# A change to a kernel

A Trainium2 kernel in raw Bass for eight cores. Each change is traced through the code before it is run; then its result is given, and at the end why.

## The inputs

From the reference program:

~~~python
D_MODEL = 1024
BATCH = 1
SEQ = 2048
DEPTH = 1
D_MIX = D_MODEL
D_CONV = D_MIX // 2
CONV_KERNEL = 31
D_GLA_V = D_MIX - D_CONV
D_GLA_K = D_GLA_V // 2
GLA_HEADS = 4
HEAD_K = D_GLA_K // GLA_HEADS
HEAD_V = D_GLA_V // GLA_HEADS
GATE_RANK = 16
GATE_TAU = 16.0
CHUNK = 64
D_FF = ((8 * D_MODEL + 3 * 256 - 1) // (3 * 256)) * 256
D_IN = 2 * D_CONV + 2 * D_GLA_K + 2 * D_GLA_V + GATE_RANK
EPS = 1e-6
kernel_name = "hybrid_conv_gla_adaln_block"
_drawn_inputs = setup_inputs
def setup_inputs(seed: int = 0) -> dict:
    key = jax.random.key(seed)
    ks = jax.random.split(key, 20)
    f32 = jnp.float32
    def nrm(k, shape, scale):
        return jax.random.normal(k, shape, f32) * scale
    return {
        "x": nrm(ks[0], (BATCH, SEQ, D_MODEL), 1.0),
        "c": nrm(ks[1], (BATCH, D_MODEL), 1.0),
        "w_ada": nrm(ks[2], (DEPTH, D_MODEL, 6 * D_MODEL), D_MODEL ** -0.5),
        "b_ada": nrm(ks[3], (DEPTH, 6 * D_MODEL), 0.02),
        "g_mix": 1.0 + nrm(ks[4], (DEPTH, D_MODEL), 0.02),
        "w_in": nrm(ks[5], (DEPTH, D_MODEL, D_IN), D_MODEL ** -0.5),
        "conv_w": nrm(ks[6], (DEPTH, CONV_KERNEL, D_CONV), CONV_KERNEL ** -0.5),
        "conv_b": nrm(ks[7], (DEPTH, D_CONV), 0.02),
        "ln_g": 1.0 + nrm(ks[8], (DEPTH, D_CONV), 0.02),
        "ln_b": nrm(ks[9], (DEPTH, D_CONV), 0.02),
        "w_a2": nrm(ks[10], (DEPTH, GATE_RANK, D_GLA_K), GATE_RANK ** -0.5),
        "b_a2": nrm(ks[11], (DEPTH, D_GLA_K), 0.02),
        "gla_norm_g": 1.0 + nrm(ks[12], (DEPTH, HEAD_V), 0.02),
        "w_out": nrm(ks[13], (DEPTH, D_MIX, D_MODEL), D_MIX ** -0.5),
        "g_ffn": 1.0 + nrm(ks[14], (DEPTH, D_MODEL), 0.02),
        "w_ffn_in": nrm(ks[15], (DEPTH, D_MODEL, 2 * D_FF), D_MODEL ** -0.5),
        "w_ffn_out": nrm(ks[16], (DEPTH, D_FF, D_MODEL), D_FF ** -0.5),
        "w_ada_final": nrm(ks[17], (D_MODEL, 2 * D_MODEL), D_MODEL ** -0.5),
        "b_ada_final": nrm(ks[18], (2 * D_MODEL,), 0.02),
        "g_final": 1.0 + nrm(ks[19], (D_MODEL,), 0.02),
    }
def setup_inputs(seed=0):
    import zlib
    import numpy as np
    out = dict(_drawn_inputs(seed))
    spreads = {}
    factors = {'g_mix': 4.868,
     'conv_b': 48.919,
     'ln_g': 64.0,
     'ln_b': 64.0,
     'b_a2': 8.0,
     'gla_norm_g': 8.0,
     'g_ffn': 15.584,
     'g_final': 9.499,
     'b_ada_final': 3.147}
    for name, (base, spread) in spreads.items():
        noise = np.random.default_rng([zlib.crc32(name.encode()), seed]).standard_normal(out[name].shape)
        drawn = base * np.exp(spread * noise) if base else spread * noise
        out[name] = __import__('jax').numpy.asarray(drawn.astype(out[name].dtype))
    for name, factor in factors.items():
        out[name] = (out[name] * factor).astype(out[name].dtype)
    return out
~~~

## The kernel

This version passes the check below. Parts that the changes do not touch are left out, as marked.

~~~python
from contextlib import ExitStack
import numpy as np
import concourse.bass as bass
from concourse import mybir
ALU = mybir.AluOpType
ACT = mybir.ActivationFunctionType
F32 = mybir.dt.float32
F32R = mybir.dt.float32r
U8 = mybir.dt.uint8
CORES = 8
P = 128
EPS = 1e-6
GATE_TAU = 16.0
C = 128
LEVELS = [64, 32, 16, 8, 4, 2, 1]
T, D = 2048, 1024
OWN = T // CORES
NCH = OWN // C
TAPS, DC = 31, 512
HALO = TAPS - 1
TH = HALO + OWN
KD = D // P
CT = DC // P
RANK, DK = 16, 256
KT = DK // P
HV, DV = 512, 128
# ... lines 27 to 30 left out
PT = (T - OWN) // P
KA = RANK + DK
A = KT * NCH
W = 1024
RAW = 5
SPLIT = 6
# ... lines 37 to 39 left out
L = range(len(LEVELS))
# ... lines 41 to 44 left out
FIRST = (["a", "k0", "k1", "q0", "q1"] + [f"{s}{j}" for j in range(CT) for s in ("cg", "cv")]
         + [f"v{i}" for i in range(4)])
EARLIER = [n for i in range(PT + 1) for n in [f"xt{i}"] * (i < PT) + [f"xn{i - 1}"] * (i > 0)]
GATES = [f"og{j}" for j in range(CT)]
WOUT = [f"wo{k}" for k in range(KD)]
FFN = [f"{s}{f}" for f in range(FT) for s in ("ga", "up", "dn")]
STREAM = FIRST + EARLIER + GATES + WOUT + FFN
LAG = 2
# ... lines 53 to 57 left out
    USED += ([f"ga{_f}", f"up{_f}"] if _f < FT else []) + ([f"dn{_f - 1}"] if _f else [])
# ... lines 59 to 68 stand in the diff
         + [(PLACE[f"xn{i}"] + RAW, s) for i in sorted(BESIDE_TILE) for s in BESIDE_TILE[i]]
         + [(PLACE["ga0"], s) for s in BESIDE_OUT]
         + [(PLACE[f"dn{f}"] + 3 + RAW, s) for f in sorted(BESIDE_FFN) for s in BESIDE_FFN[f]])
SUMS = [s for _, s in FREED]
# ... lines 73 to 84 stand in the diff
COL, NCOL = {}, 0
# ... lines 86 to 88 left out
class Line:
    def __init__(self, sem, names):
        self.sem, self.names, self.next = sem, list(names), 0
        self.at = {n: i + 1 for i, n in enumerate(self.names)}
    def done(self, instruction, name):
        assert self.names[self.next] == name, (self.names[self.next], name)
        self.next = (self.next + 1) % len(self.names)
        instruction.then_inc(self.sem, 1)
    def wait(self, engine, name, unit=0):
        value = unit * len(self.names) + self.at[name]
        if value > 0:
            engine.wait_ge(self.sem, value)
def build_program():
# ... lines 102 to 122 left out
    d_cw = dram("cw", [CT, P, W])
    d_u = dram("u_rows", [CT, P, TH + 1], kind="Internal")
# ... lines 125 to 132 left out
    with ExitStack() as ctx:
        def sem(name):
            return ctx.enter_context(nc.semaphore(name))
# ... lines 136 to 144 left out
            def restart(self, at=0):
                self.next = self.base + at
                return self
            def put(self, name, shape, dtype=F32):
                size = int(np.prod(shape)) * (1 if dtype == U8 else 4)
                t = nc.alloc_sbuf_tensor_at(name, [P, *shape], dtype, offset=base + self.next)
                self.next += (size + 31) // 32 * 32
                assert self.next <= self.limit, (name, self.next, self.limit)
                return t
# ... lines 154 to 156 left out
        ones = r.put("ones", [P])
# ... lines 158 to 160 left out
        valid = r.put("valid_sb", [PT])
        eps = r.put("eps", [1])
        cact = r.put("cact", [KD])
        mods = {name: r.put(name, [KD]) for name in ("m_sh1", "m_sc1", "m_sh2", "m_sc2", "gain1", "gain2")}
        e_ssq = r.put("e_ssq", [PT])
        e_rstd = r.put("e_rstd", [PT])
# ... lines 167 to 169 left out
        raw = Region(RAW * W * 4).put("raw", [RAW, W])
        hi = Region(SPLIT * W * 4).put("hi", [SPLIT, W], F32R)
        lo = Region(SPLIT * W * 4).put("lo", [SPLIT, W], F32R)
# ... lines 173 to 187 left out
        cb = r_xo.put("cb", [KA])
        e_at = r_xo.put("e_at", [C])
        e_la = r_xo.put("e_la", [2, DK])
        e_tmp = r_xo.put("e_tmp", [DK])
        e_ksum = r_xo.put("e_ksum", [DK])
# ... lines 193 to 197 left out
        u4 = [r_wka.put("u4a", [PARTS, TH - 2])]
        cw = [r_wka.put("cwa", [PARTS * GROUPS, STEP])]
        e_ka = r_wka.restart().put("e_ka", [2, KA])
        e_dec = r_wka.put("e_dec", [2, DK])
        e_hi = r_wka.put("e_hi", [2, DK], F32R)
        e_lo = r_wka.put("e_lo", [2, DK], F32R)
        sq = r_wka.restart().put("sq", [D])
# ... lines 205 to 213 left out
        r_lq = Region(28 * 1024)
        lev = r_lq.put("lev", [len(LEVELS), A * C])
        ql = r_lq.put("ql", [len(LEVELS), A, 2, C // 2])
# ... lines 217 to 229 stand in the diff
        r_g = Region(6 * A * C * 4)
        g_la = r_g.put("g_la", [A * C])
# ... lines 232 to 235 left out
        g_ecum = r_g.put("g_ecum", [A * C])
# ... lines 237 to 252 left out
        r_u = Region(CT * (TH + 1 + OWN) * 4)
# ... lines 254 to 259 stand in the diff
        la_lo = r_m.restart().put("la_lo", [2, DK], F32R)
        sog = r_m.restart().put("sog", [CT, OWN])
        r_s = Region(2 * OWN * 4)
        xrs = r_s.put("xrs", [TH])
        la_hi = r_s.restart().put("la_hi", [2, DK], F32R)
# ... lines 265 to 267 left out
        bank = [ctx.enter_context(nc.psum_tensor(f"bank{b}", [P, NM], F32)) for b in range(8)]
# ... lines 269 to 283 left out
        loaded = [sem(f"loaded{s}") for s in range(RAW)]
        ada0_in = [sem(f"ada0_in{s}") for s in range(SLOTS0)]
# ... lines 286 to 293 stand in the diff
        set_a = Line(sem("set_a"), ["cact", "later", "upto", "ones"])
        zero_p = Line(sem("zero_p"), ["u", "qd", "st", "ql"])
# ... lines 296 to 298 left out
        gain_v = Line(sem("gain_v"), ["sc1", "gain1"] + [f"sh1-{b}" for b in range(KD // 2)] + ["sh_bc", "cb", "sh2", "sc2", "gain2"])
# ... lines 300 to 305 left out
        wk_v = Line(sem("wk_v"), [f"lo{k}" for k in range(KD)])
        cb_p = Line(sem("cb_p"), ["cb"])
# ... lines 308 to 310 left out
        proj_v = Line(sem("proj_v"), [s + str(j) for j in range(CT) for s in ("uh", "cv")])
        og_a = Line(sem("og_a"), GATES)
        conv_p = Line(sem("conv_p"), [f"c{j}" for j in range(CT)])
        conv_a = Line(sem("conv_a"), [f"c{j}" for j in range(CT)])
        gl_p = Line(sem("gl_p"), ["z", "kn"] + [f"lev{l}" for l in L] + ["diag0", "diag1"])
        gl_a = Line(sem("gl_a"), ["abs", "exp", "ln", "qb0", "qb1", "ecum"] + [f"kdec{a}" for a in range(A)]
                    + ["lexp0", "lexp1", "kn"])
        gl_v = Line(sem("gl_v"), ["min", "la"] + [f"cum{a}" for a in range(A)]
# ... lines 319 to 325 stand in the diff
        e_e, e_aT, e_h, e_gh = sem("e_exp"), sem("e_aT"), sem("e_kdhi"), sem("e_gatehi")
        ev_g = Line(sem("ev_g"), ["min", "la"])
# ... lines 328 to 334 stand in the diff
                     + [n for m in LATE[3:] for n in [f"{m}-lo"] + [f"{m}-{h}" for h in range(2)]] + ["gf"])
        row_a = Line(sem("row_a"), LATE[3:])
        ln_p = Line(sem("ln_p"), ["mean", "v"])
        ln_v = Line(sem("ln_v"), ["c01", "c23", "sum"] + [f"d{j}" for j in range(CT)] + ["q01", "q23", "squares"]
# ... lines 339 to 342 left out
        s_a = Line(sem("s_a"), [f"t{k}" for k in range(KD)]
                   + ["s", "sq0", "sq1", "ln0", "rstd0", "ln1", "rstd1", "hi0", "hi1"])
        s_v = Line(sem("s_v"), [f"mt{k}" for k in range(KD)] + ["s1"]
                   + [f"{s}{n}" for n in range(NCH) for s in ("g", "sog", "y", "lo")])
        QUARTER = [(n, h) for n in range(NCH) for h in range(2)]
# ... lines 348 to 368 left out
        def through(engine, name):
            engine.wait_ge(used, RELEASED[name])
# ... lines 371 to 379 left out
        def _(sp):
            def stream(name):
# ... lines 382 to 384 left out
                sp.dma_start(raw[:, n % RAW], source(name)).then_inc(loaded[n % RAW], 16)
            def matrices(s):
                m, k = SUMS[s]
                if s >= 2:
# ... lines 389 to 412 stand in the diff
# ... lines 413 to 428 left out
            sp.dma_start(wka[:], d_wka).then_inc(wka_in, 16)
            for s in range(2):
                matrices(s)
# ... lines 432 to 445 stand in the diff
# ... lines 446 to 454 left out
        def _(pool):
            zero_p.done(pool.memset(u[:, :, TH:TH + 1], 0.0), "u")
            zero_p.done(pool.memset(qd[:], 0.0), "qd")
            xn_p.wait(pool, "ss3")
# ... lines 459 to 479 stand in the diff
                    if j:
                        pool.wait_ge(es_p, j)
                    pool.tensor_tensor(e_ksum[:], e_ksum[:], e_dec[:, j % 2], ALU.add).then_inc(es_p, 1)
# ... lines 483 to 490 left out
        def _(act):
            def first_part(name):
# ... lines 493 to 496 left out
                act.activation(hi[:, n % SPLIT], raw[:, n % RAW], ACT.Copy).then_inc(split_hi, 1)
            def earlier_rstd(i, part):
# ... lines 499 to 510 stand in the diff
                    e_sq.wait(act, "ln", i)
                    e_sq.done(act.activation(e_rstd[:, i:i + 1], e_rstd[:, i:i + 1], ACT.Exp, scale=-0.5), "rstd")
# ... lines 513 to 566 left out
            def own_levels(part):
                ls = slice(0, 4) if part == 0 else slice(4, len(LEVELS))
                gl_v.wait(act, f"subk{3 if part == 0 else L[-1]}")
                gl_a.done(act.activation(lev[:, ls], lev[:, ls], ACT.Exp), f"lexp{part}")
# ... lines 571 to 613 left out
            def earlier_gate(i):
                act.wait_ge(ep_z, i + 1)
                if i:
                    ev_g.wait(act, "la", i - 1)
                e_g.done(act.activation(e_tmp[:], bank[i % 2][:, 0:DK], ACT.Abs), "abs")
                e_g.wait(act, "abs", i)
                e_g.done(act.activation(e_tmp[:], e_tmp[:], ACT.Exp, scale=-1.0), "exp")
                e_g.wait(act, "exp", i)
                e_g.done(act.activation(e_tmp[:], e_tmp[:], ACT.Ln, bias=ones[:, 0:1]), "ln")
# ... lines 623 to 641 left out
            for part in range(2):
                earlier_rstd(0, part)
            for i in range(PT + LAG):
# ... lines 645 to 652 stand in the diff
# ... lines 653 to 656 left out
                if 1 <= i <= PT:
                    ev_g.wait(act, "la", j)
                    if j >= 2:
                        act.wait_ge(ep_r, j)
# ... lines 661 to 667 stand in the diff
                    act.wait_ge(ep_t, i + 1)
                    set_v.wait(act, "eaT")
# ... lines 670 to 675 stand in the diff
                        act.wait_ge(ev_lo, j - 1)
                        act.wait_ge(es_p, j - 1)
                    act.activation(e_dec[:, j % 2], bank[2][:, 0:DK], ACT.Exp).then_inc(e_e, 1)
# ... lines 679 to 699 left out
            def own_gate_out(j):
                through(act, f"og{j}")
                og_a.done(act.activation(sog[:, j], bank[j % 2][:, 0:OWN], ACT.Silu), f"og{j}")
# ... lines 703 to 706 left out
            s_p.wait(act, "ksum")
            through(act, f"xt{PT - 1}")
# ... lines 709 to 716 stand in the diff
            first_part("wo3")
            ln_v.wait(act, f"lo{CT - 1}")
# ... lines 719 to 725 stand in the diff
                first_part(f"wo{n + 4}")
# ... lines 727 to 774 left out
        def _(dve):
            def second_part(name):
                n = PLACE[name]
                dve.wait_ge(split_hi, n + 1)
                dve.tensor_tensor(lo[:, n % SPLIT], raw[:, n % RAW], hi[:, n % SPLIT].bitcast(F32),
                                  ALU.subtract).then_inc(split_lo, 1)
# ... lines 781 to 815 left out
                gain_v.done(dve.tensor_tensor(mods["m_sh1"][:, 2 * b:2 * b + 2], bank[1 + b][:, 0:2],
                                              vecs[:, COL["sh1"] + 2 * b:COL["sh1"] + 2 * b + 2], ALU.add), f"sh1-{b}")
# ... lines 818 to 820 left out
            for k in range(KD):
                h_a.wait(dve, f"hi{k}")
                gain_v.wait(dve, f"sh1-{k // 2}")
                h_v.done(dve.scalar_tensor_tensor(h_lo[:, k], xo[:, k], mods["m_sh1"][:, k:k + 1], h_hi[:, k].bitcast(F32),
                                                  ALU.add, ALU.subtract), f"lo{k}")
                if k % 2 and k // 2 + 2 < KD // 2:
                    own_shift(k // 2 + 2)
                if k == 1:
# ... lines 829 to 837 stand in the diff
            def fold(k0, k1):
                for k in range(k0, k1):
                    wk_a.wait(dve, f"hi{k}")
# ... lines 841 to 845 left out
                gain_v.done(dve.tensor_copy(cb[:], bank[7][:, 0:KA]), "cb")
# ... lines 847 to 884 left out
            def own_picks(l0, l1):
                if l0 == 0:
                    zero_p.wait(dve, "st")
                for l in range(l0, l1):
                    s = LEVELS[l]
                    gl_p.wait(dve, f"lev{l}")
                    if l:
                        gl_v.wait(dve, f"pick{l - 1}")
                    gl_v.done(dve.copy_predicated(pairs(st_all, s)[:, :, s:2 * s],
                                                  masks[:, l * NM:(l + 1) * NM].rearrange("p (r w) -> p r w", w=s),
                                                  bank[4 + (l + 2) % 4][:].rearrange("p (r w) -> p r w", w=s)), f"pick{l}")
            def own_diagonal():
                gl_v.wait(dve, f"pick{L[-1]}")
                for n in range(NCH):
                    gl_p.wait(dve, f"diag{n}")
                    gl_v.done(dve.copy_predicated(st[:, n].rearrange("p h t -> p (h t)"), masks[:, len(LEVELS) * NM:
                                                  (len(LEVELS) + 1) * NM], bank[5 + n][:]), f"pickd{n}")
# ... lines 902 to 926 left out
            def mask(l):
# ... lines 928 to 931 left out
                set_v.done(dve.tensor_copy(to, of.rearrange("p (a w) -> p a w", a=1).to_broadcast([P, NM // w, w])), f"mask{l}")
# ... lines 933 to 939 stand in the diff
# ... lines 940 to 943 left out
                if n in beside:
# ... lines 945 to 952 stand in the diff
# ... lines 953 to 977 left out
            def row_sum(to, name, h, b):
                dve.wait_ge(row_in[{"gt1": 0, "gt2": 1, "scf": 2, "shf": 3}[name]], 16)
                sum_p.wait(dve, f"{name}-{h}")
                row_v.done(dve.tensor_tensor(to[:, half(h)], b[:], to[:, half(h)], ALU.add), f"{name}-{h}")
            def second_gain():
                sum_p.wait(dve, "sc2")
                gain_v.done(dve.tensor_tensor(mods["m_sc2"][:], bank[3][:, 0:KD], vecs[:, COL["sc2"]:COL["sc2"] + KD], ALU.add), "sc2")
                gain_v.wait(dve, "sc2")
                gain_v.done(dve.scalar_tensor_tensor(mods["gain2"][:], mods["m_sc2"][:], 1.0,
# ... lines 987 to 1019 stand in the diff
                    second_part(f"og{i - PT + 1}")
# ... lines 1021 to 1066 stand in the diff
                s_v.wait(dve, f"g{n}")
# ... lines 1068 to 1070 left out
                s_v.done(dve.tensor_tensor(oy[:, n], bank[0 if n == 0 else 3][:], rs[:, n], ALU.mult), f"y{n}")
# ... lines 1072 to 1079 stand in the diff
                if step == 0:
# ... lines 1081 to 1129 left out
                ff_v.done(dve.tensor_tensor(act_lo[:, f % 2], af[:, f % 2], act_hi[:, f % 2].bitcast(F32), ALU.subtract), "lo")
# ... lines 1131 to 1163 left out
        def _(pe):
# ... lines 1165 to 1167 left out
            def free(ins, name):
                free.count += 1
                assert RELEASED[name] == free.count, name
                ins.then_inc(used, 1)
# ... lines 1172 to 1250 left out
            def own_diagonal():
                gl_a.wait(pe, "qb1")
                for n in range(NCH):
                    gl_v.wait(pe, f"pick{3 + n}")
                    for f in range(KT):
                        ins = pe.matmul(bank[5 + n][:, f * 2 * C:(f + 1) * 2 * C], fn(g_k[:], f, n),
                                        qd[:, f * NCH + n].rearrange("p e t -> p (e t)"), start=True, stop=True)
                    gl_p.done(ins, f"diag{n}")
            def second_shift():
                ada_v.wait(pe, f"sh2{KD - 1}")
# ... lines 1261 to 1268 stand in the diff
                    proj_a.wait(pe, f"cg{CT - 1}")
                else:
                    conv_a.wait(pe, f"c{j - 1}")
                for g in range(GROUPS):
                    for q in range(PARTS):
                        ins = pe.matmul(b[q * STEP:(q + 1) * STEP, j % 2 * OWN:(j % 2 + 1) * OWN], cw[buf][:, q * GROUPS + g],
# ... lines 1275 to 1281 stand in the diff
                    for m in range(NCH):
# ... lines 1283 to 1296 left out
            def earlier_project(i):
# ... lines 1298 to 1303 left out
                else:
                    for name in PROJ[-4:]:
                        if PROJ.index(name) % 4 == i % 4:
                            (proj_v if name in BY_V else proj_a).wait(pe, name)
                c = [slice(k * P, (k + 1) * P) for k in range(KD)]
# ... lines 1309 to 1315 stand in the diff
                    set_a.wait(pe, "upto")
# ... lines 1317 to 1324 left out
            def earlier_turn(i):
                pe.wait_ge(ev_ka, i + 1)
                pe.transpose(bank[i % 2][:, KA:KA + P], e_ka[:, i % 2, 0:P], eye[:]).then_inc(ep_t, 1)
            def earlier_gate(i):
                pe.wait_ge(e_aT, i + 1)
                if i == 0:
                    set_v.wait(pe, "eaT")
                pe.matmul(bank[i % 2][:, 0:DK], e_at[0:RANK + 1, :], a2[0:RANK + 1, :], start=True, stop=True).then_inc(ep_z, 1)
            def earlier_update(i, part):
# ... lines 1334 to 1338 left out
                for k in range(part * KD // 2, (part + 1) * KD // 2):
                    c = slice(k * P, (k + 1) * P)
                    for n, (x_part, k_part) in enumerate(((hi, e_hi), (hi, e_lo), (lo, e_hi))):
                        ins = pe.matmul(m_bank[k], x_part[:, s, c], k_part[:, i % 2], start=i == n == k % 2 == 0,
# ... lines 1343 to 1353 stand in the diff
                    if name != "gt2":
                        row_v.wait(pe, f"{LATE[LATE.index(name) - 1]}-1")
                    set_a.wait(pe, "ones")
                    pe.matmul(b[:], ones_r[:], p_hi[:, half(h)], start=True, stop=False)
                    ins = pe.matmul(b[:], ones_r[:], p_lo[:, half(h)], start=False, stop=True)
                sum_p.done(ins, f"{name}-{h}")
# ... lines 1360 to 1366 stand in the diff
                    ln_p.done(pe.matmul(bank[3][:, OWN:2 * OWN], ones[:], csq[0], start=True, stop=True), "v")
            def gate(j):
                s = made(f"og{j}")
                if j < 2:
                    ev_g.wait(pe, "min", PT - 2 + j)
                else:
                    og_a.wait(pe, f"og{j - 2}")
                c = [slice(k * P, (k + 1) * P) for k in range(KD)]
# ... lines 1375 to 1388 stand in the diff
                    gate(i - PT)
                if i == PT + 1:
# ... lines 1391 to 1415 stand in the diff
# ... lines 1416 to 1422 left out
            for h in range(HEADS):
                f, r = head(h)
# ... lines 1425 to 1431 stand in the diff
                    ln_v.wait(pe, f"lo{k}")
                else:
                    s_v.wait(pe, f"lo{n}")
                y_hi, y_lo = (yc_hi, yc_lo) if k < CT else (yg_hi, yg_lo)
                return three(out_bank[n][h][:], [(y_hi[:, k % CT, chunk(n)], y_lo[:, k % CT, chunk(n)],
                                                  hi[:, s, half(h)], lo[:, s, half(h)])], start=k == 0, stop=k == KD - 1)
            def attend(n):
# ... lines 1439 to 1445 stand in the diff
                    ln_a.wait(pe, "ln")
# ... lines 1447 to 1454 left out
            def attention_squares(n):
# ... lines 1456 to 1458 left out
                else:
# ... lines 1460 to 1474 stand in the diff
                    if (n, h) == QUARTER[-1]:
# ... lines 1476 to 1542 left out
    cw = np.zeros((CT, SHIFTS, STEP, PARTS, GROUPS, STEP), np.float32)
# ... lines 1544 to 1577 left out
    before = np.concatenate([np.zeros((T - OWN, D), x.dtype), x], axis=0)
# ... lines 1579 to 1592 left out
~~~

## The check

Each version is built for the chip and then run in the instruction-level simulator with its race detector on. The run must end, and the outputs must be finite and agree with the reference within bounds. A version can fail by a data race, a semaphore race, a deadlock, NaN or inf, wrong values, a read of memory that it has not written, or a refusal by the build. The simulator fills memory that was never written with NaN and refuses most reads of bytes that still belong to an earlier tile.

## Change 1, to the kernel above

~~~diff
--- before.py
+++ after.py
@@ -59,10 +59,10 @@
 PLACE = {name: n for n, name in enumerate(STREAM)}
 RELEASED = {name: n + 1 for n, name in enumerate(USED)}
 LATE = ["sh2", "sc2", "gt1", "gt2", "scf", "shf"]
-BESIDE_OWN = ({0: [("sh2", 0), ("sh2", 1)], 7: [("sh2", 7)]} | {n: [("sh2", n + 1)] for n in range(1, 6)}
-              | {n: [("sc2", n - 11)] for n in range(11, 17)})
-GT1_LATE = 1
-BESIDE_TILE = {2: [("sc2", 6)], 3: [("sc2", 7)]} | {i: [("gt1", i - 4)] for i in range(4, 4 + KD - GT1_LATE)}
+BESIDE_OWN = {n: [("sh2", k)] for k, n in enumerate((0, 1, 4, 6, 7, 9, 11, 13))}
+GT1_LATE = 2
+BESIDE_TILE = ({1: [("sc2", 0)], 2: [("sc2", 1)], 3: [("sc2", 2), ("sc2", 3)], 4: [("sc2", 4)], 5: [("sc2", 5), ("sc2", 6)],
+                7: [("sc2", 7)], 9: [("gt1", 0), ("gt1", 1)], 10: [("gt1", 2)], 12: [("gt1", 3), ("gt1", 4)], 13: [("gt1", 5)]})
 BESIDE_OUT = [("gt1", k) for k in range(KD - GT1_LATE, KD)]
 BESIDE_FFN = {m * 6 + j: [(LATE[3 + m], 2 * j), (LATE[3 + m], 2 * j + 1)] for m in range(3) for j in range(KD // 2)}
 FREED = ([(n + AHEAD + RAW, s) for n in sorted(BESIDE_OWN) for s in BESIDE_OWN[n]]
@@ -73,12 +73,11 @@
 GROUPS, PARTS = 8, 4
 SHIFTS = 4
 STEP = P // SHIFTS
-CONV_AFTER = {"v0": 0, "v2": 1}
-CONV_TILE = {1: 2, 2: 3}
-CONV_NORM = {5: -1, 8: 0, 10: 1, 13: 2}
-ROWS_OUT = {14: 0, 16: 1, 18: 2, 20: 3}
-ROWS_BACK = {15: 0, 17: 1, 23: 2, 25: 3}
-WV_AFTER = ["xn3", "xn5", "xn7", "xn9"]
+CONV_AFTER = {"cg3": 0, "v1": 1}
+CONV_TILE = {2: 2, 3: 3}
+CONV_BUFFER = [0, 0, 1, 2]
+SUM_TILE = 8
+WV_AFTER = ["xn5", "xn7", "xn9", "xn10"]
 WV_PART = KD // len(WV_AFTER)
 VECS = [("c", KD), ("sh1", KD), ("sc1", KD), ("sh2", KD), ("sc2", KD), ("g_mix", KD), ("g_ffn", KD), ("conv_b", CT),
         ("ln_g", CT), ("ln_b", CT), ("gla_g", 1)]
@@ -217,13 +216,15 @@
         ada0 = r_lq.restart().put("ada0", [SLOTS0, D])
         acc0 = r_lq.put("acc0", [2, D])
         sh_bc = r_lq.restart().put("sh_bc", [KD, P])
-        u4.append(r_lq.restart(7744).put("u4b", [PARTS, TH - 2]))
-        cw.append(r_lq.put("cwb", [PARTS * GROUPS, STEP]))
+        r_lq.restart()
+        for n in "bc":
+            u4.append(r_lq.put(f"u4{n}", [PARTS, TH - 2]))
+            cw.append(r_lq.put(f"cw{n}", [PARTS * GROUPS, STEP]))
         wv = r_lq.restart().put("wv_sb", [KD, HV])
         yc_hi = r_lq.put("yc_hi", [CT, OWN], F32R)
         yc_lo = r_lq.put("yc_lo", [CT, OWN], F32R)
         gt1 = r_lq.put("gt1", [D])
-        e_sqo = r_lq.restart(KD * HV * 4).put("e_sqo", [D])
+        e_sqo = r_lq.restart(KD * HV * 4 + D * 4).put("e_sqo", [D])
         rows = r_lq.restart().put("rows_sb", [4, D])
         r_qd = Region(4096)
         qd = r_qd.put("qd", [A, 2, C])
@@ -254,6 +255,7 @@
         u = r_u.put("u", [CT, TH + 1])
         conv = r_u.put("conv", [CT, OWN])
         csq = r_u.restart().put("csq", [CT, OWN])
+        e_sq0 = r_u.restart().put("e_sq0", [D])
         x1 = r_u.restart().put("x1", [NCH, D])
         r_m = Region((len(LEVELS) + 1) * NM)
         masks = r_m.put("masks_sb", [(len(LEVELS) + 1) * NM], U8)
@@ -286,8 +288,8 @@
         ada_in = [sem(f"ada_in{s}") for s in range(2)]
         row_in = [sem(f"row_in{s}") for s in range(5)]
         xown_in = sem("xown_in")
-        rows_out = sem("rows_out")
-        rows_back = [sem(f"rows_back{s}") for s in range(2)]
+        rows_out = [sem(f"rows_out{j}") for j in range(CT)]
+        rows_back = [sem(f"rows_back{b}") for b in range(3)]
         out_done = sem("out_done")
         split_hi, split_lo, used = (sem(n) for n in ("split_hi", "split_lo", "used"))
         set_v = Line(sem("set_v"), ["ones", "eps", "aT"] + [f"mask{l}" for l in range(len(LEVELS) + 1)] + ["eaT", "ksum"])
@@ -319,7 +321,7 @@
                     + [f"{s}{l}" for l in L for s in ("subq", "subk")] + ["kd"]
                     + [f"{s}{l}" for l in L for s in ("qa", "qb", "k")] + [f"pick{l}" for l in L]
                     + ["pickd0", "pickd1"])
-        qd_p = Line(sem("qd_p"), ["qd"])
+        qd_v = Line(sem("qd_v"), ["qd"])
         ep_t, ep_z, ep_r = (sem(f"ep_{n}") for n in ("turned", "gate", "sums"))
         e_sq = Line(sem("e_sq"), ["sq", "ln", "rstd"])
         e_g = Line(sem("e_g"), ["abs", "exp", "ln"])
@@ -328,7 +330,7 @@
         es_p = sem("es_ksum")
         ev_ka = sem("ev_ka")
         ev_k = sem("ev_k")
-        ev_lo, ep_gl = sem("ev_kdlo"), sem("ep_gatelo")
+        ev_lo, ev_gl = sem("ev_kdlo"), sem("ev_gatelo")
         ada_v = Line(sem("ada_v"), [f"{m}{k}" for m, k in SUMS])
         sum_p = Line(sem("sum_p"), ["sh2", "sc2"] + [f"{m}-{h}" for m in LATE[2:] for h in range(2)])
         row_v = Line(sem("row_v"), [f"gt1-{h}" for h in range(2)]
@@ -389,24 +391,6 @@
                     before = SUMS[s - 2]
                     ada_v.wait(sp, f"{before[0]}{before[1]}")
                 sp.dma_start(ada[:, s % 2], d_ada[2 + LATE.index(m), k]).then_inc(ada_in[s % 2], 16)
-            def rows_away(j):
-                proj_v.wait(sp, f"cv{j}")
-                zero_p.wait(sp, "u")
-                sp.dma_start(d_u[j], u[:, j]).then_inc(rows_out, 16)
-            def rows_again(j):
-                b = j // 2
-                if j == 0:
-                    wk_v.wait(sp, f"lo{KD - 1}")
-                    cb_p.wait(sp, "cb")
-                elif j == 2:
-                    gl_p.wait(sp, f"lev{L[-1]}")
-                else:
-                    conv_p.wait(sp, f"c{j - 1}")
-                sp.dma_start(cw[b][:].rearrange("p a m -> p (a m)"), d_cw[j]).then_inc(rows_back[b], 16)
-                sp.wait_ge(rows_out, 16 * (j + 1))
-                for s in range(SHIFTS):
-                    sp.dma_start(u4[b][s * STEP:(s + 1) * STEP], d_u[j].rearrange("(q c) t -> c q t", q=PARTS)[:, :, s:s + TH - 2]
-                                 ).then_inc(rows_back[b], 16)
             sp.dma_start(vecs[:], d_vecs).then_inc(vecs_in, 16)
             sp.dma_start(xo[:], d_xo).then_inc(xo_in, 16)
             for m, name in enumerate(M01):
@@ -432,14 +416,8 @@
             following = 2
             for n in range(RAW, len(STREAM)):
                 stream(STREAM[n])
-                if n in ROWS_OUT:
-                    rows_away(ROWS_OUT[n])
-                if n in ROWS_BACK:
-                    rows_again(ROWS_BACK[n])
                 if STREAM[n] in WV_AFTER:
-                    gl_p.wait(sp, f"lev{L[-1]}")
-                    if STREAM[n] != WV_AFTER[0]:
-                        conv_p.wait(sp, f"c{CT - 1}")
+                    conv_p.wait(sp, f"c{CT - 1}")
                     part = WV_AFTER.index(STREAM[n])
                     k = slice(part * WV_PART, (part + 1) * WV_PART)
                     sp.dma_start(wv[:, k], d_wv[:, k]).then_inc(wv_in, 16)
@@ -459,21 +437,35 @@
             zero_p.done(pool.memset(st[:], 0.0), "st")
             m0_p.wait(pool, f"sh1-{KD // 2 - 1}")
             zero_p.done(pool.memset(ql[:], 0.0), "ql")
+            def rows_away(j):
+                proj_v.wait(pool, f"uh{j}")
+                proj_v.wait(pool, f"cv{j}")
+                zero_p.wait(pool, "u")
+                pool.dma_start(d_u[j], u[:, j]).then_inc(rows_out[j], 16)
+            def rows_again(j):
+                b = CONV_BUFFER[j]
+                if j == 0:
+                    wk_v.wait(pool, f"lo{KD - 1}")
+                    cb_p.wait(pool, "cb")
+                elif j == 1:
+                    conv_p.wait(pool, "c0")
+                else:
+                    gl_p.wait(pool, f"lev{L[-1]}")
+                pool.dma_start(cw[b][:].rearrange("p a m -> p (a m)"), d_cw[j]).then_inc(rows_back[b], 16)
+                pool.wait_ge(rows_out[j], 16)
+                for s in range(SHIFTS):
+                    pool.dma_start(u4[b][s * STEP:(s + 1) * STEP], d_u[j].rearrange("(q c) t -> c q t", q=PARTS)[:, :, s:s + TH - 2]
+                                   ).then_inc(rows_back[b], 16)
+            rows_away(0)
+            rows_again(0)
+            rows_away(1)
+            rows_away(2)
+            rows_again(1)
+            rows_away(3)
+            rows_again(2)
+            rows_again(3)
             set_v.wait(pool, "ksum")
             for i in range(PT + LAG):
-                if 1 <= i <= PT:
-                    j = i - 1
-                    pool.wait_ge(e_gh, i)
-                    if j == 0:
-                        gl_v.wait(pool, f"pick{L[-1]}")
-                    if j >= 2:
-                        pool.wait_ge(ep_r, j)
-                    pool.tensor_tensor(la_lo[:, j % 2], e_la[:, j % 2], la_hi[:, j % 2].bitcast(F32), ALU.subtract).then_inc(ep_gl, 1)
-                if i == 1:
-                    gl_p.wait(pool, "diag1")
-                    gl_a.wait(pool, "ecum")
-                    qd_p.done(pool.tensor_tensor(qd[:], qd[:], g_ecum[:].rearrange("p (a o t) -> p a o t", a=A, o=1)
-                                                 .to_broadcast([P, A, 2, C]), ALU.mult), "qd")
                 if 2 <= i:
                     j = i - 2
                     pool.wait_ge(ev_k, j + 1)
@@ -499,12 +491,12 @@
                 n = PLACE[f"xn{i}"]
                 if part == 0:
                     act.wait_ge(loaded[n % RAW], 16 * (n // RAW + 1))
-                    if i < 2:
-                        through(act, STREAM[n - 1 - SPLIT])
+                    if i == 0:
+                        for j in range(CT):
+                            act.wait_ge(rows_out[j], 16)
                     elif i == 2:
                         gl_p.wait(act, f"lev{L[-1]}")
-                    squares = hi[:, (n - 1) % SPLIT] if i < 2 else e_sqo[:]
-                    e_sq.done(act.activation(squares, raw[:, n % RAW], ACT.Square, accum_out=e_ssq[:, i:i + 1]), "sq")
+                    e_sq.done(act.activation(e_sq0[:] if i < 2 else e_sqo[:], raw[:, n % RAW], ACT.Square, accum_out=e_ssq[:, i:i + 1]), "sq")
                 else:
                     e_sq.wait(act, "sq", i)
                     e_sq.done(act.activation(e_rstd[:, i:i + 1], e_ssq[:, i:i + 1], ACT.Ln, scale=1.0 / D, bias=eps[:]), "ln")
@@ -645,8 +637,8 @@
                 j = i - 1
                 if i - 1 in CONV_TILE:
                     conv_out(CONV_TILE[i - 1])
-                if i in (9, 12):
-                    conv_norm((9, 12).index(i))
+                if i in (7, 10):
+                    conv_norm((7, 10).index(i))
                 if i == 2:
                     gl_p.wait(act, f"lev{L[-1]}")
                     act.dma_start(gt1[:], d_rows[0]).then_inc(row_in[0], 16)
@@ -661,7 +653,7 @@
                     act.activation(la_hi[:, j % 2], e_la[:, j % 2], ACT.Copy).then_inc(e_gh, 1)
                 for name in {PT - 1: ["og0"], PT: ["og1", "og2"]}.get(i, []):
                     first_part(name)
-                if i + 1 < PT:
+                if 0 < i and i + 1 < PT:
                     for part in range(2):
                         earlier_rstd(i + 1, part)
                 if i < PT:
@@ -670,6 +662,9 @@
                     if i:
                         act.wait_ge(ep_z, i)
                     act.activation(e_at[0:RANK, :], bank[i % 2][0:RANK, KA:KA + C], ACT.Copy).then_inc(e_aT, 1)
+                if i == 0:
+                    for part in range(2):
+                        earlier_rstd(1, part)
                 if 1 <= i <= PT:
                     act.wait_ge(ep_r, i)
                     if j >= 2:
@@ -709,8 +704,9 @@
             for k in range(KD):
                 s_a.done(act.activation(mt[:, k], bank[2][:, 0:DK], ACT.Copy, scale=mods["m_sh1"][:, k:k + 1]), f"t{k}")
             first_part("wo0")
+            own_gate_out(2)
             first_part("wo1")
-            own_gate_out(2)
+            own_gate_out(3)
             first_part("wo2")
             s_p.wait(act, "kv")
             s_a.done(act.activation(state0[:], bank[2][:, 0:KT * DV].rearrange("p (f v) -> p f v", f=KT), ACT.Copy), "s")
@@ -719,7 +715,6 @@
             act.dma_start(x1[:], d_xown.rearrange("n p d -> p n d")).then_inc(xown_in, 16)
             for i in range(4):
                 act.dma_start(rows[:, i], d_rows[1 + i]).then_inc(row_in[1 + i], 16)
-            own_gate_out(3)
             for n in range(NCH):
                 s_p.wait(act, f"o{n}")
                 s_a.done(act.activation(rs[:, n], bank[0 if n == 0 else 3][:], ACT.Square), f"sq{n}")
@@ -829,9 +824,8 @@
                     second_part(STREAM[1])
             second_part(STREAM[2])
             def shift_columns():
-                for k in range(KD):
-                    ins = dve.tensor_scalar(sh_bc[:, k], ones[:], mods["m_sh1"][:, k:k + 1], None, ALU.mult)
-                gain_v.done(ins, "sh_bc")
+                gain_v.done(dve.tensor_copy(sh_bc[:], mods["m_sh1"][:].rearrange("p (k o) -> p k o", o=1).to_broadcast([P, KD, P])),
+                            "sh_bc")
             def second_shift():
                 sum_p.wait(dve, "sh2")
                 gain_v.done(dve.tensor_tensor(mods["m_sh2"][:], bank[7][:, 0:KD], vecs[:, COL["sh2"]:COL["sh2"] + KD], ALU.add), "sh2")
@@ -933,7 +927,7 @@
             beside = {0: shift_columns, 2: lambda: fold(0, 4), 3: lambda: (own_gate(), fold(4, KD), shift_products()),
                       4: lambda: own_subtract(0, 2), 5: lambda: own_subtract(2, 4), 7: lambda: own_subtract(4, 6),
                       8: lambda: (own_subtract(6, 7), own_kd()), 9: lambda: own_levels(0, 2),
-                      10: lambda: (own_levels(2, 4), second_shift()), 12: lambda: own_levels(4, 6), 13: lambda: own_levels(6, 7)}
+                      10: lambda: own_levels(2, 4), 12: lambda: own_levels(4, 6), 13: lambda: own_levels(6, 7), 16: second_shift}
             for n, name in enumerate(FIRST):
                 if STREAM[n + AHEAD] in FIRST + ["xt0"]:
                     second_part(STREAM[n + AHEAD])
@@ -945,8 +939,9 @@
                     beside[n]()
                 if 5 <= n < 5 + len(LEVELS) + 1:
                     mask(n - 5)
-            set_v.done(dve.memset(e_at[0:RANK + 1, :], 1.0), "eaT")
-            set_v.done(dve.memset(e_ksum[:], 0.0), "ksum")
+                if n == 13:
+                    set_v.done(dve.memset(e_at[0:RANK + 1, :], 1.0), "eaT")
+                    set_v.done(dve.memset(e_ksum[:], 0.0), "ksum")
             def conv_norm(step):
                 if step == -1:
                     conv_a.wait(dve, f"c{CT - 1}")
@@ -987,33 +982,72 @@
                                                      vecs[:, COL["g_ffn"]:COL["g_ffn"] + KD], ALU.add, ALU.mult), "gain2")
             def earlier_gate(i):
                 gate = e_la[:, i % 2]
+                e_g.wait(dve, "abs", i)
                 if i >= 2:
-                    dve.wait_ge(ep_gl, i - 1)
-                e_g.wait(dve, "abs", i)
+                    dve.wait_ge(ev_gl, i - 1)
                 ev_g.done(dve.tensor_scalar(gate, bank[i % 2][:, 0:DK], 0.0, 1.0 / GATE_TAU, ALU.min, ALU.mult), "min")
                 e_g.wait(dve, "ln", i)
                 ev_g.wait(dve, "min", i)
                 ev_g.done(dve.scalar_tensor_tensor(gate, e_tmp[:], -1.0 / GATE_TAU, gate, ALU.mult, ALU.add), "la")
-            for i in range(PT + LAG):
+            def earlier_gate_rest(i):
+                dve.wait_ge(e_gh, i + 1)
+                if i >= 2:
+                    dve.wait_ge(ep_r, i)
+                dve.tensor_tensor(la_lo[:, i % 2], e_la[:, i % 2], la_hi[:, i % 2].bitcast(F32), ALU.subtract).then_inc(ev_gl, 1)
+            def earlier_keys(i):
+                e_sq.wait(dve, "rstd", i)
+                through(dve, f"xt{i}")
+                if i >= 2:
+                    dve.wait_ge(ev_k, i - 1)
+                    dve.wait_ge(ep_t, i - 1)
+                if i == 0:
+                    gain_v.wait(dve, "cb")
+                    conv_p.wait(dve, "c1")
+                dve.scalar_tensor_tensor(e_ka[:, i % 2], bank[i % 2][:, 0:KA], e_rstd[:, i:i + 1], cb[:],
+                                         ALU.mult, ALU.add).then_inc(ev_ka, 1)
+            def earlier_decayed(j):
+                dve.wait_ge(e_e, j + 1)
+                dve.wait_ge(ev_ka, j + 1)
+                dve.scalar_tensor_tensor(e_dec[:, j % 2], e_ka[:, j % 2, RANK:KA], valid[:, j:j + 1], e_dec[:, j % 2],
+                                         ALU.mult, ALU.mult).then_inc(ev_k, 1)
+            def earlier_rest(j):
+                dve.wait_ge(e_h, j + 1)
+                dve.wait_ge(ev_k, j + 1)
+                if j >= 2:
+                    through(dve, f"xn{j - 2}")
+                dve.scalar_tensor_tensor(e_lo[:, j % 2], e_dec[:, j % 2], e_rstd[:, j:j + 1], e_hi[:, j % 2].bitcast(F32),
+                                         ALU.mult, ALU.subtract).then_inc(ev_lo, 1)
+            def carried_queries():
+                gl_p.wait(dve, "diag1")
+                gl_a.wait(dve, "ecum")
+                qd_v.done(dve.tensor_tensor(qd[:], qd[:], g_ecum[:].rearrange("p (a o t) -> p a o t", a=A, o=1)
+                                            .to_broadcast([P, A, 2, C]), ALU.mult), "qd")
+            earlier_keys(0)
+            second_part("xt1")
+            own_picks(0, 3)
+            earlier_gate(0)
+            own_picks(3, 4)
+            earlier_gate_rest(0)
+            second_part("xn0")
+            earlier_keys(1)
+            own_picks(4, 5)
+            earlier_decayed(0)
+            second_part("xt2")
+            own_picks(5, len(LEVELS))
+            earlier_rest(0)
+            own_diagonal()
+            second_part("xn1")
+            for m, k in BESIDE_TILE[1]:
+                vector_step(m, k)
+            for i in range(2, PT + LAG):
                 j = i - 1
-                if 2 <= i <= PT:
+                if i <= PT:
                     earlier_gate(j)
+                    earlier_gate_rest(j)
+                if i < PT:
+                    earlier_keys(i)
                 if i + 1 < PT:
                     second_part(f"xt{i + 1}")
-                if i < PT:
-                    e_sq.wait(dve, "rstd", i)
-                    through(dve, f"xt{i}")
-                    if i >= 2:
-                        dve.wait_ge(ev_k, i - 1)
-                        dve.wait_ge(ep_t, i - 1)
-                    if i == 0:
-                        gain_v.wait(dve, "cb")
-                    dve.scalar_tensor_tensor(e_ka[:, i % 2], bank[i % 2][:, 0:KA], e_rstd[:, i:i + 1], cb[:],
-                                             ALU.mult, ALU.add).then_inc(ev_ka, 1)
-                if i == 0:
-                    own_picks(0, len(LEVELS))
-                    earlier_gate(0)
-                    own_diagonal()
                 if i == PT - 1:
                     second_part(f"xn{i}")
                 if i in (PT - 1, PT):
@@ -1021,46 +1055,46 @@
                 elif i == PT + 1:
                     second_part("og2")
                     second_part("og3")
-                if 1 <= i <= PT:
-                    dve.wait_ge(e_e, j + 1)
-                    dve.wait_ge(ev_ka, j + 1)
-                    dve.scalar_tensor_tensor(e_dec[:, j % 2], e_ka[:, j % 2, RANK:KA], valid[:, j:j + 1], e_dec[:, j % 2],
-                                             ALU.mult, ALU.mult).then_inc(ev_k, 1)
+                if i <= PT:
+                    earlier_decayed(j)
                 if i < PT - 1:
                     second_part(f"xn{i}")
+                if i <= PT:
+                    earlier_rest(j)
                 for m, k in BESIDE_TILE.get(i, []):
                     vector_step(m, k)
-                if 1 <= i <= PT:
-                    dve.wait_ge(e_h, j + 1)
-                    dve.wait_ge(ev_k, j + 1)
-                    if j >= 2:
-                        through(dve, f"xn{j - 2}")
-                    dve.scalar_tensor_tensor(e_lo[:, j % 2], e_dec[:, j % 2], e_rstd[:, j:j + 1], e_hi[:, j % 2].bitcast(F32),
-                                             ALU.mult, ALU.subtract).then_inc(ev_lo, 1)
-                if i == 6:
+                if i == 4:
+                    conv_norm(-1)
+                elif i == 6:
+                    conv_norm(0)
+                elif i == 8:
+                    conv_norm(1)
+                    carried_queries()
+                elif i == 9:
                     second_gain()
-                if i in CONV_NORM:
-                    conv_norm(CONV_NORM[i])
+                elif i == 11:
+                    conv_norm(2)
             through(dve, f"xn{PT - 1}")
             for k in range(KD):
                 s_a.wait(dve, f"t{k}")
                 s_v.done(dve.scalar_tensor_tensor(mt[:, k], m_bank[k], mods["gain1"][:, k:k + 1], mt[:, k], ALU.mult, ALU.add), f"mt{k}")
             second_part("wo0")
+            conv_norm(3)
             second_part("wo1")
-            conv_norm(3)
+            second_part("wo2")
             s_p.wait(dve, "kv")
             s_a.wait(dve, "s")
             for f in range(KT):
                 ins = dve.scalar_tensor_tensor(state1[:, f], state0[:, f], g_ecum[:, (f * NCH + 1) * C - 1:(f * NCH + 1) * C],
                                                bank[2][:, (KT + f) * DV:(KT + f + 1) * DV], ALU.mult, ALU.add)
             s_v.done(ins, "s1")
-            second_part("wo2")
             second_part("wo3")
-            second_part("wo4")
             for m, k in BESIDE_OUT:
                 vector_step(m, k)
+            second_part("wo4")
+            second_part("wo5")
             for n in range(NCH):
-                second_part(f"wo{5 + n}")
+                second_part(f"wo{6 + n}")
                 s_a.wait(dve, f"rstd{n}")
                 s_v.done(dve.tensor_scalar(rs[:, n], rs[:, n], vec("gla_g"), HEAD_K ** -0.5, ALU.mult, ALU.mult), f"g{n}")
                 og_a.wait(dve, f"og{CT - 1}")
@@ -1072,8 +1106,8 @@
                 s_a.wait(dve, f"hi{n}")
                 s_v.done(dve.tensor_tensor(yg_lo[:, :, chunk(n)], oy[:, n].rearrange("p (h t) -> p h t", h=HEADS),
                                            yg_hi[:, :, chunk(n)].bitcast(F32), ALU.subtract), f"lo{n}")
-                row_sum(gt1, "gt1", n, bank[1])
-            second_part("wo7")
+            for h in range(2):
+                row_sum(gt1, "gt1", h, bank[1 + h])
             second_part("ga0")
             second_part("up0")
             def residual(line, gains, n, h, step):
@@ -1261,8 +1295,8 @@
                 gain_v.wait(pe, "cb")
                 column_sum(bank[7], pacc, sum_p, "sh2")
             def convolve(j):
-                b, buf = bank[6 if j < 2 else 3], j // 2
-                pe.wait_ge(rows_back[buf], 16 * (SHIFTS + 1) * (j % 2 + 1))
+                b, buf = bank[6 if j < 2 else 3], CONV_BUFFER[j]
+                pe.wait_ge(rows_back[buf], 16 * (SHIFTS + 1) * (2 if j == 1 else 1))
                 if j == 0:
                     gain_v.wait(pe, "gain1")
                 elif j == 2:
@@ -1275,7 +1309,7 @@
                                         u4[buf][:, q, SHIFTS * g:SHIFTS * g + OWN], start=g == 0, stop=g == GROUPS - 1,
                                         skip_group_check=True)
                 conv_p.done(ins, f"c{j}")
-            beside = {2: own_gate, 3: shift_products, 10: second_shift, 12: own_kn}
+            beside = {2: own_gate, 3: shift_products, 12: own_kn, 15: second_shift}
             for n, name in enumerate(FIRST):
                 if name[0] == "v":
                     s, i = made(name), int(name[1])
@@ -1309,7 +1343,7 @@
                 ins = three(b[:, 0:KA], [(hi[:, s, c[k]], lo[:, s, c[k]], wk_hi[:, k], wk_lo[:, k]) for k in range(KD)])
                 free(ins, f"xt{i}")
             def earlier_decays(i):
-                pe.wait_ge(ep_gl, i + 1)
+                pe.wait_ge(ev_gl, i + 1)
                 if i:
                     pe.wait_ge(e_e, i)
                 else:
@@ -1343,11 +1377,11 @@
                                         stop=i == PT - 1 and n == 2, skip_group_check=True)
                 return ins
             def row_sum(name, h, b):
-                if h:
+                if h and name != "gt1":
                     row_v.wait(pe, f"{name}-0")
                 if name == "gt1":
                     ada_v.wait(pe, f"{name}{KD - 1}")
-                    s_a.wait(pe, "ln0")
+                    s_a.wait(pe, f"ln{h}")
                     ins = pe.matmul(b[:], ones[:], pacc[:, half(h)], start=True, stop=True)
                 else:
                     row_v.wait(pe, f"{name}-lo")
@@ -1360,7 +1394,6 @@
             def conv_norm(step):
                 if step == 0:
                     ln_v.wait(pe, "sum")
-                    gain_v.wait(pe, "gain2")
                     ln_p.done(pe.matmul(bank[3][:, 0:OWN], ones[:], crs[:], start=True, stop=True), "mean")
                 else:
                     ln_v.wait(pe, "squares")
@@ -1375,14 +1408,21 @@
                 free(three(bank[j % 2][:, 0:OWN], [(hi[:, s, c[k]], lo[:, s, c[k]], h_hi[:, k, HALO:TH], h_lo[:, k, HALO:TH])
                                                    for k in range(KD)]), f"og{j}")
             earlier_project(0)
-            for l in L:
-                own_level(l)
-                if l == 2:
-                    earlier_turn(0)
-                if l == 5:
-                    earlier_gate(0)
+            own_level(0)
+            own_level(1)
+            earlier_turn(0)
+            own_level(2)
+            earlier_gate(0)
+            own_level(3)
+            earlier_project(1)
+            earlier_decays(0)
+            own_level(4)
+            earlier_turn(1)
+            own_level(5)
+            earlier_gate(1)
+            own_level(6)
             own_diagonal()
-            for i in range(1, PT + LAG):
+            for i in range(2, PT + LAG):
                 if i < PT:
                     earlier_project(i)
                 else:
@@ -1391,25 +1431,24 @@
                     pe.wait_ge(es_p, PT)
                     pe.wait_ge(e_e, PT)
                     s_p.done(pe.matmul(bank[2][:, 0:DK], ones[:], e_ksum[:], start=True, stop=True), "ksum")
-                if i >= LAG:
-                    earlier_update(i - LAG, 0)
+                if i in CONV_TILE:
+                    convolve(CONV_TILE[i])
+                earlier_update(i - LAG, 0)
                 if i < PT:
                     earlier_turn(i)
                 if i <= PT:
                     earlier_decays(i - 1)
-                if i >= LAG:
-                    free(earlier_update(i - LAG, 1), f"xn{i - LAG}")
+                free(earlier_update(i - LAG, 1), f"xn{i - LAG}")
                 if i < PT:
                     earlier_gate(i)
-                if i in CONV_TILE:
-                    convolve(CONV_TILE[i])
-                if i == 4:
+                if i in (5, 9):
+                    conv_norm((5, 9).index(i))
+                if i == SUM_TILE:
                     ada_v.wait(pe, f"sc2{KD - 1}")
-                    conv_a.wait(pe, f"c{CT - 1}")
+                    ln_v.wait(pe, f"d{CT - 1}")
                     column_sum(bank[3], pacc, sum_p, "sc2")
-                if i in (7, 11):
-                    conv_norm((7, 11).index(i))
             gate(2)
+            gate(3)
             s_v.wait(pe, f"mt{KD - 1}")
             pe.wait_ge(wv_in, 16 * len(WV_AFTER))
             def head(h):
@@ -1425,7 +1464,6 @@
                 ins = pe.matmul(bank[2][r, (KT + f) * DV:(KT + f + 1) * DV], kn[:, f * NCH, r], vn[:, 0, h * DV:(h + 1) * DV],
                                 start=True, stop=True)
             s_p.done(ins, "kv")
-            gate(3)
             def project_out(k, n, h):
                 s = made(f"wo{k}")
                 if k < CT:
@@ -1439,7 +1477,7 @@
                 b = bank[0 if n == 0 else 3]
                 if n == 0:
                     s_a.wait(pe, "s")
-                    qd_p.wait(pe, "qd")
+                    qd_v.wait(pe, "qd")
                     og_a.wait(pe, "og2")
                 else:
                     s_v.wait(pe, "s1")
@@ -1460,15 +1498,15 @@
                     s_v.wait(pe, "s1")
                 s_p.done(pe.matmul(bank[1 if n == 0 else 2][:], ones[:], rs[:, n], start=True, stop=True), f"ss{n}")
             for k in range(CT):
+                for n, h in QUARTER:
+                    ins = project_out(k, n, h)
+                free(ins, f"wo{k}")
                 if k < NCH:
                     attend(k)
                 if 1 <= k <= NCH:
                     attention_squares(k - 1)
-                for n, h in QUARTER:
-                    ins = project_out(k, n, h)
-                free(ins, f"wo{k}")
-                if k >= NCH:
-                    row_sum("gt1", k - NCH, bank[1])
+            for h in range(2):
+                row_sum("gt1", h, bank[1 + h])
             for n, h in QUARTER:
                 for k in range(CT, KD):
                     ins = project_out(k, n, h)
~~~

### Trace

1. Hunks in order.
- Constants: BESIDE_OWN, BESIDE_TILE, GT1_LATE and the CONV tables move the modulation sums and convolutions to other tiles. Three convolution buffers and four `rows_out` semaphores replace two and one.
- Memory in r_lq: u4b/cwb and u4c/cwc start at 0, and `e_sqo` moves up by 4096. In r_u a new `e_sq0` appears.
- Lines: `qd_p` becomes `qd_v`, and `ep_gl` becomes `ev_gl`.
- SP loses rows_away and rows_again. Pool gains both, and loses la_lo and qd.
- ACT: `earlier_rstd` uses `e_sq0` for tiles 0 and 1 after waiting for all rows_out. The call for tile 1 moves behind the e_at copy, conv_norm moves to 7 and 10, and gate 3 comes earlier.
- DVE: shift_columns becomes one copy. Tile work 0 and 1 is interleaved with own_picks. la_lo and qd arrive here, and gt1 row sums use banks 1 and 2.
- PE: tiles 0 and 1 (project, turn, gate, decays 0) are interleaved with own_level. The loop starts at 2, and gates, attend and row sums are reordered.

2. Sum order. BESIDE_OWN gives sh2 0..7. BESIDE_TILE gives sc2 0,1,2,3,4,5,6,7 and then gt1 0..5. BESIDE_OUT gives gt1 6,7, matching `GT1_LATE = 2`. DVE runs tile 1's list explicitly after own_diagonal, and the others in the loop from 2, so the order of SUMS holds. In gain_v the order is "cb", "sh2", "sc2": second_shift sits at n = 16 and second_gain at i = 9. This agrees with the assert in `Line.done`.

3. r_lq bytes. TH = 286. u4 takes 4·284·4 = 4544 and cw 32·32·4 = 4096, so b and c together end at 17280. lev takes 14336 and ql 14336, 28672 in all, the whole region. Does rows_again(2) overwrite levels still in use? It carries `gl_p.wait(pool, f"lev{L[-1]}")`, and the Trainium skill's TensorE page says matmuls complete in program order, so PE's level reads are finished. rows_again(3) repeats the wait. wv (0..16384) waits for `c3`. `e_sqo` is now 20480..24576, clear of u4c/cwc and lying on yc_lo, which DVE writes in conv_norm(3), after its `e_sq.wait(dve, "rstd", i)` for every tile.

4. `e_sq0` occupies the first 4096 of u's 4·287·4 = 4592 bytes. Is u still being read by the DMA? ACT waits for all four `rows_out[j]` at 16, and the skill's DMA page says the full 16 means the data has landed. csq shares these bytes, but DVE has waited for rstd 1 before conv_norm(-1) at i = 4.

5. Pool's queue before its loop: rows_away(0), rows_again(0), away 1, away 2, rows_again(1) waiting for `c0`, away 3, rows_again(2) and (3) waiting for lev6. Can ACT's wait for rows_out[3] block c0? That wait is in earlier_rstd(0), just before the tile loop, whereas c0 is issued after cg3 in the first phase and needs rows_back[0] at 80 = 16·5. It closes on that order: rows_away(3) stands before the lev6 wait.

6. e_ka lies on u4a/cwa. The first writer is earlier_keys(0), with `conv_p.wait(dve, "c1")`, and buffer 0 serves only convolutions 0 and 1. e_dec, e_hi and e_lo follow through ev_ka, the gate and the decays. This place is ordered.

7. la_lo on DVE: `earlier_gate_rest(i)` waits for `e_gh` at i+1, and from i = 2 for ep_r at i. For the rewrite of e_la, `dve.wait_ge(ev_gl, i - 1)` covers the subtraction two tiles back. Both inputs are in SBUF at 128 partitions, legal for VectorE. qd: `gl_p.wait(dve, "diag1")` and "ecum" stand before the multiply, and PE waits for `qd_v`.

8. The new PE interleaving against ACT, by hand. PE runs: project(0), lev0, lev1, turn(0), lev2, gate(0), lev3, project(1), decays(0), lev4, turn(1), lev5, gate(1), lev6, own_diagonal.
- gate(0) waits `pe.wait_ge(e_aT, 1)`. ACT at i = 0 skips the earlier_rstd call, because of `0 < i`, waits for ep_t ≥ 1 (turn(0), already issued) and copies e_at, so e_aT = 1. Then it runs `earlier_rstd(1, part)`, whose part 0 has neither an `i == 0` nor an `i == 2` wait. So tile 0 goes through.
- DVE earlier_keys(1) gets rstd 1 and ev_ka reaches 2, so turn(1) can run and ep_t becomes 2.

9. Now ACT at i = 1. Does its e_at copy depend on anything later in PE's list? The printed order is: the la_hi copy for j = 0, then `if 0 < i and i + 1 < PT:` with i = 1 and PT = (2048−256)/128 = 14, so `earlier_rstd(2, 0)` runs. Its part 0 contains `elif i == 2:` and `gl_p.wait(act, f"lev{L[-1]}")`, with L[-1] = 6. Only after both parts come `act.wait_ge(ep_t, i + 1)` and `act.activation(e_at[0:RANK, :], ...).then_inc(e_aT, 1)`. So e_aT reaches 2 only when lev6 is done.

10. PE's side: `earlier_gate(1)` begins with `pe.wait_ge(e_aT, i + 1)`, i.e. e_aT ≥ 2, and stands before `own_level(6)`. gl_p has z, kn, lev0..lev6, so lev6 is value 9. After lev5 it is 8, and the name assert in `Line.done` lets the ninth increment be only lev6. Could another engine supply it? The later name is incremented by PE's own_level(6), behind the blocked wait. Could e_aT have another increment? Printed code shows one, per ACT tile. So ACT waits for gl_p ≥ 9 held by PE, and PE waits for e_aT ≥ 2 held by ACT.

11. In the code before the change, all seven levels preceded project(1) on PE, so the same ACT wait was met. Moving earlier_rstd behind the e_at copy was done for tile 1 only. Engine queues are in order, so neither wait can be passed by.

12. The body of own_level is left out, but no order inside it moves lev6's signal ahead of the blocked gate. Others stop as a consequence: Pool's rows_again(2) waits for lev6, and DVE stops at the gate of tile 1 or at pick 6.

13. Remaining places, briefly. In the PE tail, gt1 row sums use banks 1 and 2 after `ln0` and `ln1`. `free` order is kept: og2, og3, then wo0. Nothing met earlier than the cycle shows a fault.

14. Weighing: the cycle between ACT's lev6 wait in earlier_rstd(2) and PE's earlier_gate(1) before own_level(6) is closed on every schedule and involves no timing. The accesses before it appear ordered. The forecast is a hang in the simulator, with ACT and PE stopped at tile 1.

Verdict before the run: it deadlocks (chance of passing: 3 in 100).

### Result

The version deadlocked.

~~~text
DeadlockException: Deadlock detected!
simulate(): machine quiescent with 5 timeline(s) still parked — deadlock:
  Core 0: ACT waits for PE, PE waits for ACT.
  Core 0: ACT is stuck at I-858 (EventSemaphore, just before kernel.py:499): gl_p (Sem154) is 8 and must be >= 9. PE I-3687 (Matmult, kernel.py:1282) would add 1, but comes 7 instructions after I-3680, where PE is stuck; 2 more instructions would add to it.
  Core 0: PE is stuck at I-3680 (EventSemaphore, just before kernel.py:1366): e_aT (Sem164) is 1 and must be >= 2. ACT I-867 (Activation, kernel.py:664) would add 1, but comes 9 instructions after I-858, where ACT is stuck; 12 more instructions would add to it.
  Core 0: SP is stuck at I-250 (EventSemaphore, just before kernel.py:387): split_lo (Sem133) is 20 and must be >= 21. DVE I-2113 (TensorTensor, kernel.py:774) would add 1, but comes 4 instructions after I-2109, where DVE is stuck; 102 more instructions would add to it.
  Core 0: PL is stuck at I-576 (EventSemaphore, just before kernel.py:454): gl_p (Sem154) is 8 and must be >= 9. PE I-3687 (Matmult, kernel.py:1282) would add 1, but comes 7 instructions after I-3680, where PE is stuck; 2 more instructions would add to it.
  Core 0: DVE is stuck at I-2109 (EventSemaphore, just before kernel.py:1011): e_exp (Sem163) is 0 and must be >= 1. ACT I-869 (Activation, kernel.py:673) would add 1, but comes 11 instructions after I-858, where ACT is stuck; 13 more instructions would add to it.
~~~

## Trying a fix

Steps 9 and 10 found this: ACT sits in `earlier_rstd(2, 0)` with gl_p at 8 of 9, PE in `earlier_gate(1)` with e_aT at 1 of 2. SP, Pool and DVE follow. A repair must let tile 1's `e_at` copy precede ACT's wait for level 6, keeping PE's interleaving.

~~~diff
--- before.py
+++ after.py
@@ -654,5 +654,5 @@
                 for name in {PT - 1: ["og0"], PT: ["og1", "og2"]}.get(i, []):
                     first_part(name)
-                if 0 < i and i + 1 < PT:
+                if 1 < i and i + 1 < PT:
                     for part in range(2):
                         earlier_rstd(i + 1, part)
@@ -663,7 +663,7 @@
                         act.wait_ge(ep_z, i)
                     act.activation(e_at[0:RANK, :], bank[i % 2][0:RANK, KA:KA + C], ACT.Copy).then_inc(e_aT, 1)
-                if i == 0:
+                if i < 2:
                     for part in range(2):
-                        earlier_rstd(1, part)
+                        earlier_rstd(i + 1, part)
                 if 1 <= i <= PT:
                     act.wait_ge(ep_r, i)
~~~

At tile 1 ACT now needs only `turn(1)` and `gate(0)`, both before PE's blocked gate; e_aT reaches 2, PE issues level 6, and the wait before `e_sqo` passes. The order of names in `e_sq` is unchanged, and `e_sqo` keeps its guard. DVE's `earlier_decayed(0)` comes after pick 4, so level 6 should not need it. The main risk is a later fault in the reordered tail, where left-out ACT lines place the last `wo` splits. Chance of passing: 80 in 100.

The patched version failed with a data race.

~~~text
PsumBankConflict: PSUM bank conflict (core 0): DVE READ(bank3) and the earlier PE WRITE(bank3) both use PSUM bank 3, partitions 0-31, and nothing orders them: the earlier instruction is PE instruction #1062 and engine DVE is only synchronized with PE instructions through #1048. Two engines may not access one 2048-byte PSUM bank within the same 32-partition quadrant at the same time, reads included and whether or not their bytes overlap (here partitions 0-127 on PE and 0-127 on DVE): the bank is one single-ported RAM per partition and the hardware does not arbitrate. On trn2 the NEFF runs to completion and NRT reports TRAINIUM_NC_ERROR_TYPE_PSUM_COLLISION (NRT_EXEC_COMPLETED_WITH_ERR, code 1004), a colliding read can return corrupted data and a colliding Activation or DVE write is mostly dropped; measured for every pairing of a PE write, an Activation read or write and a DVE read or write in one block, clean across quadrants and across banks. Order the two with a semaphore wait, or put them on different banks. (neuron-cc's scheduler fences such pairs, in a pass concourse does not run;
~~~

### A second try, on top of the first

The first fault is gone: the run passes tile 1, and a fault it hid shows. The message, cut at its end, names a DVE read and a PE write of bank 3; DVE knows PE through #1048, the write is #1062. In tile 9 DVE's `second_gain` reads the `sc2` sum, last ordered behind `earlier_decays(8)` through e_exp. PE then issues 12 update matmuls, `earlier_gate(9)` and the `v` matmul: 14, which fits. `v` waits only for "squares", which DVE signals in tile 8, before that read. The change moved `second_gain` behind the squares and dropped `gain_v.wait(pe, "gain2")` from step 0, which had ordered both sums. PE must wait for the read before `v`; the name "sc2" is its exact end, and no tile has to move.

~~~diff
--- before.py
+++ after.py
@@ -1398,4 +1398,5 @@
                 else:
                     ln_v.wait(pe, "squares")
+                    gain_v.wait(pe, "sc2")
                     ln_p.done(pe.matmul(bank[3][:, OWN:2 * OWN], ones[:], csq[0], start=True, stop=True), "v")
             def gate(j):
~~~

The wait puts DVE's only read of the `sc2` sum before PE's `v`. DVE reaches it in tile 9 using xt9, `decays(8)` and the `sc2` sum, all issued by PE before the wait, so no cycle appears in the printed code; the mean is guarded by "d3". The risk is another bank pair further on, above all gt1's second half, now in bank 2, against left-out feed-forward code, or a stop at the last `wo` splits. Chance of passing: 77 in 100.

The patched version passed the check.

The run confirms both cures in the simulator; it was not run on a chip. `gain_v.wait(pe, "sc2")` orders the read before `v`. It holds `v` back until DVE has read the `sc2` sum. That DVE signals "squares" in tile 8 rests on the left-out body of `conv_norm`; calling `second_gain` ahead of `conv_norm(1)` on DVE, not tried, is another place. In the first try "A repair must" is too strong: PE's `earlier_gate(1)` could instead go behind `own_level(6)`, which was not tried. "ACT now needs only" leaves out DVE's "la" of tile 0. No hunk was tested alone.

## Why change 1 failed

Two rules decide the case. An engine's increments are queued behind its own waits, so two engines that each wait for the other's later increment never move; this comes from the code and the message. The ACT wait also stood in the kernel before the change. It was harmless there because the loop over `l in L` issued all seven levels before tile 1. A chip would hang as well, since the Trainium skill's page on debugging hangs lists unsatisfiable semaphore waits as a cause.

The second rule comes from the second message: two engines may not use one PSUM bank in the same 32-partition quadrant without an order between them, even on different bytes. The `sc2` sum lies in columns 0 to 7 of bank 3 and `v` in columns 256 to 511. Before the change, DVE called `second_gain` at i = 6 and PE held the mean, and with it `v`, until "gain2" was done.

The trace in hindsight. The forecast was right, and steps 9 and 10 decided it.

Step 12 is false in "DVE stops at the gate of tile 1 or at pick 6". DVE stopped earlier, in `earlier_decayed(0)`, at `dve.wait_ge(e_e, j + 1)`, because ACT's e_dec instruction comes after the blocked wait. Its Pool claim holds. For the same reason step 8's "So tile 0 goes through" is true of tile 0's gate only: its decayed keys were never formed.

The trace does not weigh the removed `gain_v.wait(pe, "gain2")` against the new place of `second_gain`. That second fault lay behind the cycle, and the first run could not show it.

Step 3 rests on the left-out body of conv_norm for the writer of yc_lo. The first run did not reach the orderings of steps 2 to 7 past the cycle; the patched version ran through them and passed.

To carry over. When one engine's tile work is moved in among another phase's steps, list every wait that the partner engine meets before the increment the moved work needs, including waits inside prefetch helpers for the next tile, and check that none names a step now placed after it. When a wait is removed because its partner has moved, find every later access to the same PSUM bank or the same bytes that it also ordered.
